# A change to a kernel

A Trainium2 kernel in Tile. Each change is traced through the code before it is run; then its result is given, and at the end why.

## The inputs

From the reference program:

~~~python
D_MODEL = 1024
BATCH = 1
SEQ = 256
DEPTH = 1
N_HEADS = 8
HEAD_DIM = 64
ATTN_WIDTH = N_HEADS * HEAD_DIM
MOBA_BLOCK = 256
MOBA_TOPK = 3
Q_CHUNK = 64
ROPE_THETA = 500000.0
ROT_DIM = HEAD_DIM // 4
CONV_GROUPS = 8
CONV_WIDTH = 512
CONV_K = 3
D_FF = 2816
FFN_CONV_K = 3
GATE_WIDTH = 2 * D_MODEL
IN_WIDTH = 3 * ATTN_WIDTH + 3 * CONV_WIDTH + GATE_WIDTH
DEEPNORM_ALPHA = (2.0 * DEPTH) ** 0.25
DEEPNORM_BETA = (8.0 * DEPTH) ** -0.25
LN_EPS = 1e-5
kernel_name = "hybrid_moba_shortconv_convffn_deepnorm"
_drawn_inputs = setup_inputs
def setup_inputs(seed: int = 0) -> dict:
    key = jax.random.key(seed)
    ks = jax.random.split(key, 16)
    f32 = jnp.float32
    nrm = lambda k, shape, s: jax.random.normal(k, shape, f32) * s
    return {
        "x": jax.random.normal(ks[0], (BATCH, SEQ, D_MODEL), f32),
        "positions": jnp.broadcast_to(jnp.arange(SEQ, dtype=jnp.int32), (BATCH, SEQ)),
        "w_in": nrm(ks[1], (DEPTH, D_MODEL, IN_WIDTH), D_MODEL ** -0.5),
        "b_gate": nrm(ks[2], (DEPTH, GATE_WIDTH), 0.1),
        "w_attn_out": nrm(ks[3], (DEPTH, ATTN_WIDTH, D_MODEL), ATTN_WIDTH ** -0.5),
        "conv_w_mix": nrm(ks[4], (DEPTH, CONV_K, CONV_WIDTH), CONV_K ** -0.5),
        "w_conv_out": nrm(ks[5], (DEPTH, CONV_WIDTH, D_MODEL), CONV_WIDTH ** -0.5),
        "w_o": nrm(ks[6], (DEPTH, D_MODEL, D_MODEL), DEEPNORM_BETA * D_MODEL ** -0.5),
        "ln1_g": 1.0 + nrm(ks[7], (DEPTH, D_MODEL), 0.02),
        "ln1_b": nrm(ks[8], (DEPTH, D_MODEL), 0.02),
        "w_up": nrm(ks[9], (DEPTH, D_MODEL, 2 * D_FF), D_MODEL ** -0.5),
        "conv_w_ffn": nrm(ks[10], (DEPTH, FFN_CONV_K, 2 * D_FF), FFN_CONV_K ** -0.5),
        "w_down": nrm(ks[11], (DEPTH, D_FF, D_MODEL), DEEPNORM_BETA * D_FF ** -0.5),
        "ln2_g": 1.0 + nrm(ks[12], (DEPTH, D_MODEL), 0.02),
        "ln2_b": nrm(ks[13], (DEPTH, D_MODEL), 0.02),
    }
def setup_inputs(seed=0):
    import zlib
    import numpy as np
    out = dict(_drawn_inputs(seed))
    spreads = {}
    factors = {'b_gate': 5.188, 'ln1_g': 2.749, 'ln1_b': 2.867, 'ln2_g': 2.891, 'ln2_b': 2.747}
    for name, (base, spread) in spreads.items():
        noise = np.random.default_rng([zlib.crc32(name.encode()), seed]).standard_normal(out[name].shape)
        drawn = base * np.exp(spread * noise) if base else spread * noise
        out[name] = __import__('jax').numpy.asarray(drawn.astype(out[name].dtype))
    for name, factor in factors.items():
        out[name] = (out[name] * factor).astype(out[name].dtype)
    return out
~~~

## The kernel

This version passes the check below. Parts that the changes do not touch are left out, as marked.

~~~python
import math
from contextlib import ExitStack
import concourse.bass as bass
import concourse.tile as tile
from concourse import mybir
from concourse._compat import with_exitstack
F32 = mybir.dt.float32
F32R = mybir.dt.float32r
BF16 = mybir.dt.bfloat16
I32 = mybir.dt.int32
U16 = mybir.dt.uint16
AF = mybir.ActivationFunctionType
ALU = mybir.AluOpType
P = 128
S = 256
D = 1024
KT = D // P
H = 8
HD = 64
AW = 512
CW = 512
DFF = 2816
NP = DFF // P
ALPHA = 2.0 ** 0.25
EPS = 1e-5
SCALE = 1.0 / math.sqrt(HD)
NEG = -1e30
INV_FREQ = [1.0, 0.1939227432012558, 0.03760603070259094, 0.007292664609849453,
            0.0014142135623842478, 0.00027424818836152554, 5.318295734468848e-05,
            1.0313385246263351e-05]
TWO_PI = 6.283185307179586
PI_LO = 3.1415925
MAGIC = 12582912.0
def two_pi_parts(n, bits):
    parts, rest = [], TWO_PI
    for _ in range(n):
        e = math.floor(math.log2(rest))
        q = 2.0 ** (e - bits + 1)
        c = math.floor(rest / q) * q
        parts.append(c)
        rest -= c
    parts.append(rest)
    return parts
CHUNK = 2048
PIECES = {0: (0, 512, 768, 1280, 1792), 1: (0, 768, 1792), **{c: (0, 1024, 2048) for c in range(36, 41)}}
OFF_B, OFF_C, OFF_H, OFF_G = 3 * AW, 3 * AW + CW, 3 * AW + 2 * CW, 3 * AW + 3 * CW
TAIL = 8
LAST = 4
DOWNS = {3: 2, 4: 1, 5: 2, 6: 2, 7: 1, 8: 2, 9: 2, 10: 2}
def ffn_order():
    out, d = [], 0
    for c in range(NP // 2):
        out.extend(("up", c, v) for v in range(4))
        for _ in range(DOWNS.get(c, 0)):
            out.append(("dn", d, 0))
            d += 1
    out.extend(("dn", i, 0) for i in range(d, NP))
    assert d == NP - TAIL
    return out
def plan():
    chunks, units, first = [], [], {}
    def chunk(*us):
        c, off = len(chunks), 0
        chunks.append([])
        for k, n, blocks in us:
            chunks[c].append(len(units))
            units.append((c, off, k, n, blocks))
            off += k * n
        assert off <= CHUNK
    def mark(name):
        first[name] = len(units)
    def rows(w, k):
        chunk(*[(1, D, [(w, k + u, k + u + 1, 0, D)]) for u in range(2)])
    mark("qkv")
    for k in range(KT):
        chunk((1, S, [("xT", k, k + 1, 0, S)]),
              (2, 512, [("w_in", k, k + 1, 0, 1024)]),
              (1, 512, [("w_in", k, k + 1, 1024, 1536)]))
    for off in (OFF_H, OFF_C, OFF_B):
        mark(off)
        for half in range(2):
            chunk(*[(2, 512, [("w_in", k, k + 1, off, off + 512) for k in (4 * half + 2 * u, 4 * half + 2 * u + 1)])
                    for u in range(2)])
    for nb in range(4):
        mark(("g", nb))
        for half in range(2):
            chunk(*[(2, 512, [("w_in", k, k + 1, OFF_G + nb * 512, OFF_G + nb * 512 + 512)
                              for k in (4 * half + 2 * u, 4 * half + 2 * u + 1)]) for u in range(2)])
    for nh in range(2):
        for nm in ("co", "ao"):
            mark((nm, nh))
            chunk(*[(2, 512, [(nm, k, k + 1, nh * 512, nh * 512 + 512) for k in (2 * u, 2 * u + 1)]) for u in range(2)])
    mark("wo")
    for k in range(0, 8, 2):
        rows("w_o", k)
    order = ffn_order()
    for o in range(0, len(order), 2):
        us = []
        for e, (kind, c, v) in enumerate(order[o:o + 2]):
            if kind == "up":
                first.setdefault(("up", c), len(units) + e)
                us.append((2, 512, [("w_up", k, k + 1, a + (2 * c + i) * P, a + (2 * c + i + 1) * P)
                                    for k in (2 * v, 2 * v + 1) for i in range(2) for a in (0, DFF)]))
            else:
                first["dn", c] = len(units) + e
                us.append((1, D, [("w_dn", c, c + 1, 0, D)]))
        chunk(*us)
    return chunks, units, first
def transfers(chunks, units):
    out, at = [], 0
    for c, us in enumerate(chunks):
        end = units[us[-1]][1] + units[us[-1]][2] * units[us[-1]][3]
        cuts = PIECES.get(c, (0, end))
        assert cuts[-1] == end
        out.append([])
        for a, b in zip(cuts, cuts[1:]):
            out[c].append((a, b, at))
            at += P * (b - a)
    return out
@with_exitstack
def layer_kernel(ctx: ExitStack, tc: tile.TileContext, x, wpack, cpack, b_gate, ln1_g, ln1_b, ln2_g, ln2_b, out):
    nc = tc.nc
    cst = ctx.enter_context(tc.tile_pool(name="cst", bufs=1))
    big = ctx.enter_context(tc.tile_pool(name="big", bufs=1))
    wp = ctx.enter_context(tc.tile_pool(name="wp", bufs=1))
    tmp = ctx.enter_context(tc.tile_pool(name="tmp", bufs=1))
    psum = ctx.enter_context(tc.tile_pool(name="psum", bufs=4, space=bass.MemoryType.PSUM))
    single = ExitStack()
    ps_pool = single.enter_context(tc.tile_pool(name="qk", bufs=2, space=bass.MemoryType.PSUM))
    ctx.enter_context(tc.manual_schedule())
    def acc_bank(name):
        return psum.tile([P, 512], F32, tag="acc", name=name)
    def ps_bank(name):
        return ps_pool.tile([P, 512], F32, tag="ps", name=name)
    def scratch(shape, name, bufs=None, tag="scr"):
        return tmp.tile(shape, F32, tag=tag, name=name, bufs=bufs or 5)
    halves = None
    xr = None
    RAW_BUFS, HL_BUFS = 4, 11
    RAW_HOMES = {4: "d8", 5: "e8", 6: "rows", 7: "x"}
    EARLY = RAW_BUFS + len(RAW_HOMES)
    chunks, plan_units, U = plan()
    blocks = transfers(chunks, plan_units)
    units = [dict(chunk=c, off=off, shape=(k, n), h=None, l=None) for c, off, k, n, _ in plan_units]
    raws = []
    hold = []
    def issue_dma(c):
        c = min([c] + hold)
        while len(raws) <= c and len(raws) < len(chunks):
            i = len(raws)
            if i in RAW_HOMES:
                t = big.tile([P, CHUNK], F32, tag=RAW_HOMES[i], name=f"raw{i}")
            else:
                t = wp.tile([P, CHUNK], F32, tag="raw", name=f"raw{i}", bufs=RAW_BUFS)
            raws.append(t)
            for j, (a, b, off) in enumerate(blocks[i]):
                queue = nc.scalar if i == 0 and j % 2 else nc.sync
                queue.dma_start(t[:, a:b], wpack[off:off + P * (b - a)].rearrange("(p n) -> p n", p=P))
    def issue_ready():
        while len(raws) < len(chunks) and all(units[u]["l"] is not None for u in chunks[len(raws) - RAW_BUFS]):
            n = len(raws)
            issue_dma(n)
            if len(raws) == n:
                return
    def load_xr():
        nonlocal xr
        xr = big.tile([P, 2, D], F32, tag="x", name="xr")
        nc.sync.dma_start(xr, x[0].rearrange("(t p) d -> p t d", p=P))
    LAST_UNITS = [U["dn", i] for i in range(NP - LAST, NP)]
    negmean = cst.tile([P, LAST], F32, name="negmean")
    unread = []
    def alloc(u, part, tag):
        k, n = units[u]["shape"]
        units[u][part] = wp.tile([P, k, n], F32R, tag=tag, name=f"{tag}{u}", bufs=HL_BUFS)
    def split_start(u):
        issue_dma(units[u]["chunk"] + RAW_BUFS - 1)
        alloc(u, "h", "wh")
        alloc(u, "l", "wl")
        return units[u]["h"], units[u]["l"]
    def split_h(u):
        issue_dma(units[u]["chunk"] + RAW_BUFS - 1)
        alloc(u, "h", "wh")
        if u in LAST_UNITS:
            j = LAST_UNITS.index(u)
            if j == 0:
                unread.append(big.tile([P, D], F32, tag="x", name="unread"))
            nc.scalar.activation(unread[0], raw_of(u)[:, 0], AF.Copy, scale=-1.0 / D, accum_out=negmean[:, j:j + 1])
            nc.scalar.activation(units[u]["h"], raw_of(u), AF.Identity, bias=negmean[:, j:j + 1])
        else:
            nc.scalar.activation(units[u]["h"], raw_of(u), AF.Copy)
    def split_l(u):
        alloc(u, "l", "wl")
        if u in LAST_UNITS:
            j = LAST_UNITS.index(u)
            nc.vector.scalar_tensor_tensor(units[u]["l"], raw_of(u), negmean[:, j:j + 1], units[u]["h"].bitcast(F32),
                                           op0=ALU.add, op1=ALU.subtract)
        else:
            nc.vector.tensor_tensor(units[u]["l"], raw_of(u), units[u]["h"].bitcast(F32), op=ALU.subtract)
    def raw_of(u):
        un = units[u]
        k, n = un["shape"]
        return raws[un["chunk"]][:, un["off"]:un["off"] + k * n].rearrange("p (k n) -> p k n", k=k)
    def split_part(u, k0, k1, eng=None):
        un = units[u]
        hl_split(un["h"][:, k0:k1], un["l"][:, k0:k1], raw_of(u)[:, k0:k1], eng)
    def split(u, eng=None):
        if u < len(units) and units[u]["h"] is None:
            split_start(u)
            split_part(u, 0, units[u]["shape"][0], eng)
        elif u < len(units) and units[u]["l"] is None:
            split_l(u)
    def low(l, src, h):
        nc.vector.tensor_tensor(l, src, h.bitcast(F32), op=ALU.subtract)
    def hl_split(h, l, src, eng=None):
        nc.scalar.activation(h, src, AF.Copy)
        (eng or nc.vector).tensor_tensor(l, src, h.bitcast(F32), op=ALU.subtract)
    issue_dma(1)
    warm = acc_bank("warm")
    def warm_up(n):
        some = nc.const_aps.tensor(1.0, (P, P), BF16)
        for i in range(n):
            nc.tensor.matmul(warm[:, 0:P], some, some, start=True, stop=True)
    warm_up(31)
    mask = scratch([P, 512], "mask", tag="fc", bufs=2)
    for c in range(3):
        nc.gpsimd.memset(mask[:, c * P:(c + 1) * P], 0.0)
    nc.gpsimd.affine_select(out=mask[:, 256:384], in_=mask[:, 256:384], compare_op=ALU.is_ge, fill=NEG, base=0,
                            pattern=[[-1, P]], channel_multiplier=1)
    nc.gpsimd.affine_select(out=mask[:, 0:128], in_=mask[:, 0:128], compare_op=ALU.is_ge, fill=NEG, base=0,
                            pattern=[[-1, P]], channel_multiplier=1)
    MASK = [mask[:, 0:128], mask[:, 128:384]]
    PCOL = [slice(0, 128), slice(128, 384)]
    neghalf = cst.tile([P, 1], F32, name="neghalf")
    nc.gpsimd.memset(neghalf, -0.5)
    neghalf2 = cst.tile([P, 1], F32, name="neghalf2")
    ones32 = cst.tile([P, 2], F32, name="ones32")
    nc.gpsimd.memset(ones32, 1.0)
    ones = cst.tile([P, 2], F32R, name="ones")
    invf = cst.tile([P, 8], F32, name="invf")
    for i, f in enumerate(INV_FREQ):
        nc.gpsimd.memset(invf[:, i:i + 1], f)
    consts = cst.tile([P, 146 + 2 * KT], F32, name="consts")
    nc.sync.dma_start(consts, cpack)
    posi = consts[:, 144:146].bitcast(I32)
    LN1G, LN1B = (consts[:, 146 + i * KT:146 + (i + 1) * KT] for i in range(2))
    xT = big.tile([P, KT, 2, S], F32R, tag="xT", name="xT")
    xh, xl = xT[:, :, 0], xT[:, :, 1]
    def w_ffn(tap, j):
        return consts[:, tap * 44 + j:tap * 44 + j + 1]
    def w_mix(tap, j):
        return consts[:, 132 + tap * 4 + j:133 + tap * 4 + j]
    cs = cst.tile([P, 2, 2, 8], F32, name="cs")
    RT = {}
    def rope_tables(part):
        if part == 2:
            nc.scalar.activation(cs, RT["r"], AF.Sin)
            return
        parts = two_pi_parts(6, 4)
        if part == 1:
            n, r = RT["n"], RT["r"]
            for c in parts[1:]:
                nc.vector.scalar_tensor_tensor(r, n, -c, r, op0=ALU.mult, op1=ALU.add)
            nc.vector.tensor_scalar(r[:, 0], r[:, 0], math.pi / 2, None, op0=ALU.add)
            nc.vector.tensor_scalar(r, r, PI_LO, -PI_LO, op0=ALU.min, op1=ALU.max)
            return
        temps = scratch([P, 88], "rope_temps", tag="z", bufs=1)
        posf = temps[:, 0:2]
        nc.vector.tensor_copy(posf, posi)
        ang = temps[:, 2:18].rearrange("p (t i) -> p t i", t=2)
        nc.vector.tensor_tensor(ang, posf[:, :, None].to_broadcast([P, 2, 8]),
                                invf[:, None, :].to_broadcast([P, 2, 8]), op=ALU.mult)
        n = RT["n"] = temps[:, 18:50].rearrange("p (f t i) -> p f t i", f=2, t=2)
        r = RT["r"] = temps[:, 50:82].rearrange("p (f t i) -> p f t i", f=2, t=2)
        for f, ph in ((0, 0.25), (1, 0.0)):
            nc.vector.tensor_scalar(n[:, f], ang, 1.0 / TWO_PI, ph, op0=ALU.mult, op1=ALU.add)
        nc.vector.tensor_scalar(n, n, MAGIC, MAGIC, op0=ALU.add, op1=ALU.subtract)
        for f in range(2):
            nc.vector.scalar_tensor_tensor(r[:, f], n[:, f], -parts[0], ang, op0=ALU.mult, op1=ALU.add)
    def mm3(o, ah, al, bh, bl, start, stop):
        nc.tensor.matmul(o, ah, bh, start=start, stop=False)
        nc.tensor.matmul(o, ah, bl, start=False, stop=False)
        nc.tensor.matmul(o, al, bh, start=False, stop=stop)
    def unit_rows(u, k0, banks, ah, al, first, last, ts=(0, 1)):
        un = units[u]
        nk = un["shape"][0]
        for t in ts:
            for k in range(nk):
                mm3(banks[t], ah[:, k0 + k, t * P:(t + 1) * P], al[:, k0 + k, t * P:(t + 1) * P],
                    un["h"][:, k, :], un["l"][:, k, :], first and k == 0, last and k == nk - 1)
    LA = 4
    MIXW = (0, 0, 0, 0)
    MIXS = (10, 10, 8, 11)
    YH = (5, 6, 7, 8, 8, 9, 10, 10, 11, 11, 12, 13, 13, 14, 14, 15, 16, 17, 17, 18, 18, 18, 18, 18)
    YL = (4, 5, 6, 7, 8, 8, 9, 10, 10, 11, 11, 11, 12, 13, 13, 14, 14, 16, 17, 17, 18, 18, 18, 18)
    QK = [ps_pool.tile([P, 2, AW], F32, tag="qk", name=f"qk{t}") for t in range(2)]
    qkH = qkHT = None
    qkT = big.tile([P, 2, 2, KT, P], F32R, tag="b16", name="qkT")
    vpt = big.tile([P, 3584], F32R, tag="c16", name="vpt")
    vp = vpt[:, 0:2048].rearrange("p (t g n) -> p t g n", t=2, g=4)
    PT = vpt[:, 2048:3584].rearrange("p (a j n) -> p a j n", a=2, j=2)
    aT = yT = None
    def qk_plain(t, m):
        nonlocal qkH
        if qkH is None:
            qkH = big.tile([P, 2, 2, 2 * AW], U16, tag="rows", name="qkH")
        src = QK[t][:, m].bitcast(U16).rearrange("p (h d w) -> p w h d", d=HD, w=2)
        dst = qkH[:, t].rearrange("p w (m h d) -> p w m h d", m=2, d=HD)
        nc.scalar.activation(dst[:, :, m, :, 16:HD], src[:, :, :, 16:HD], AF.Copy)
    def rope(t):
        xv = QK[t].rearrange("p a (h d) -> p (a h) d", d=HD)[:, :, 0:16].rearrange("p h (i f) -> p h i f", i=2)
        a = scratch([P, 16, 2, 8], f"ra{t}")
        b = scratch([P, 16, 2, 8], f"rb{t}")
        co = cs[:, 0, t][:, None, None, :].to_broadcast([P, 16, 2, 8])
        si = cs[:, 1, t][:, None, None, :].to_broadcast([P, 16, 2, 8])
        nc.vector.tensor_tensor(a, xv, co, op=ALU.mult)
        nc.vector.tensor_tensor(b, xv, si, op=ALU.mult)
        nc.vector.tensor_tensor(a[:, :, 0, :], a[:, :, 0, :], b[:, :, 1, :], op=ALU.subtract)
        nc.vector.tensor_tensor(a[:, :, 1, :], a[:, :, 1, :], b[:, :, 0, :], op=ALU.add)
        dst = qkH[:, t].rearrange("p w (h d) -> p w h d", d=HD)[:, :, :, 0:16]
        nc.vector.tensor_copy(dst, a.rearrange("p h i f -> p (h i f)").bitcast(U16).rearrange("p (h d w) -> p w h d", d=16, w=2))
    def qk_transpose(t):
        nonlocal qkHT
        if qkHT is None:
            qkHT = big.tile([P, 2, 16, P], U16, tag="x", name="qkHT")
        nc.sync.dma_start_transpose(qkHT[:, t], qkH[:, t].rearrange("p w n -> p (w n)"))
    QW = {}
    def qk_words(e, t):
        w = QW[e, t] = scratch([P, 2, S], f"qw{e}{t}", tag="pr", bufs=2)
        src = qkHT[:, t].rearrange("p (w m g) q -> p w m (g q)", w=2, m=2)[:, :, :, e * 256:(e + 1) * 256]
        dst = w.rearrange("p m n -> p (m n)").bitcast(U16)
        if STEPS["qwE"][2 * e + t]:
            nc.vector.tensor_copy(dst.rearrange("p (m n w) -> p w m n", m=2, w=2), src)
        else:
            nc.scalar.activation(dst.rearrange("p (m n w) -> p m n w", m=2, w=2), src.rearrange("p w m n -> p m n w"), AF.Copy)
    def qk_part(a, e, t):
        return qkT[:, a, t].rearrange("p (m g) q -> p m (g q)", m=2)[:, :, e * 256:(e + 1) * 256]
    def qk_h(e, t):
        nc.scalar.activation(qk_part(0, e, t), QW[e, t], AF.Copy)
    def qk_l(e, t):
        low(qk_part(1, e, t), QW[e, t], qk_part(0, e, t))
    SB, SM, PR = {}, {}, {}
# ... lines 342 to 354 left out
    def masked(p):
        st = tmp.tile([P, 16], F32, tag="st", name=f"st{p}", bufs=4)
        if p == 2:
            SM["late"] = big.tile([P, 2, 2, 384], F32, tag="rows", name="sm23")
# ... lines 359 to 362 left out
        for t in (1, 0):
            for j in range(2):
                nc.vector.tensor_tensor_reduce(
                    out=sm[:, j, PCOL[t]], in0=SB[p][j][:, t * 256:t * 256 + P * (t + 1)],
                    in1=lows[:, j] if t == 0 else MASK[t], scale=SCALE,
                    scalar=-3.0e38, op0=ALU.add, op1=ALU.max, accum_out=st[:, 2 * t + j:2 * t + j + 1])
        nc.vector.tensor_scalar(st[:, 4:8], st[:, 0:4], -1.0, None, op0=ALU.mult)
        SM[p] = (sm, st)
    def exps(p):
        sm, st = SM[p]
        for t in range(2):
            for j in range(2):
                i = 2 * t + j
                nc.scalar.activation(sm[:, j, PCOL[t]], sm[:, j, PCOL[t]], AF.Exp, bias=st[:, 4 + i:5 + i],
                                     accum_out=st[:, 8 + i:9 + i])
        PR[p] = (sm, st)
    def normalize(p):
        pr, st = PR[p]
        nc.vector.reciprocal(st[:, 12:16], st[:, 8:12])
        for t in range(2):
            for j in range(2):
                i = 2 * t + j
                nc.vector.tensor_scalar(pr[:, j, PCOL[t]], pr[:, j, PCOL[t]], st[:, 12 + i:13 + i], None, op0=ALU.mult)
    def words(p):
        return PR[p][0].rearrange("p j n -> p (j n)").bitcast(U16).rearrange("p (n h) -> p h n", h=2)
    def probs_halves(p):
        nonlocal halves
        if p == 0:
            halves = big.tile([P, 2, 1536], U16, tag="x", name="halves")
        nc.vector.tensor_copy(halves[:, 0].rearrange("p (h n) -> p h n", h=2), words(p))
    def probs_T(p):
        nc.sync.dma_start_transpose(halves[:, 1].rearrange("p (m q) -> p m q", q=P), halves[:, 0])
    def probs_words(p):
        src = halves[:, 1].rearrange("p (h n) -> p h n", h=2)
        if STEPS["wE"][p]:
            nc.vector.tensor_copy(words(p), src)
        else:
            nc.scalar.activation(words(p).rearrange("p h n -> p n h"), src.rearrange("p h n -> p n h"), AF.Copy)
    def probs_h(p):
        nc.scalar.activation(PT[:, 0], PR[p][0], AF.Copy)
    def probs_l(p):
        low(PT[:, 1], PR[p][0], PT[:, 0])
    def attend(p):
        o = PR[p, "o"] = [ps_bank(f"av{p}_{j}").rearrange("p (a s) -> p a s", a=2) for j in range(2)]
        for j in range(2):
            js = slice(j * P, (j + 1) * P)
            nc.tensor.matmul(o[j], vp[:, 0, p, js], PT[:, :, j, 0:256], start=True, stop=False)
            nc.tensor.matmul(o[j][:, :, P:S], vp[:, 1, p, js], PT[:, :, j, 256:384], start=False, stop=True)
    def attend_out(p):
        PR[p, "c"] = [scratch([P, 2, S], f"ac{p}_{j}") for j in range(2)]
        for j in range(2):
            nc.scalar.activation(PR[p, "c"][j][0:HD], PR[p, "o"][j][HD:P], AF.Copy)
    def attend_sum(p):
        c, o = PR[p, "c"], PR[p, "o"]
        for j in range(2):
            nc.vector.tensor_tensor(c[0][j * HD:(j + 1) * HD], o[j][0:HD], c[j][0:HD], op=ALU.add)
        nc.vector.tensor_tensor(c[0][:, 0], c[0][:, 0], c[0][:, 1], op=ALU.add)
    def attend_h(p):
        nonlocal aT
        if aT is None:
            aT = big.tile([P, 4, 2, S], F32R, tag="d8", name="aT")
        nc.scalar.activation(aT[:, p, 0, :], PR[p, "c"][0][:, 0], AF.Copy)
    def attend_l(p):
        low(aT[:, p, 1, :], PR[p, "c"][0][:, 0], aT[:, p, 0, :])
    beside = {}
    def at(u, part, f, *a):
        beside.setdefault(u, {}).setdefault(part, []).append((f, a))
    def at_once(u, part, f, *a):
        beside.setdefault(u, {}).setdefault(part, []).insert(0, (f, a))
    done = {"h": 0, "l": 0}
    SPLIT_LAST = U[("up", 0)] + 2
    def slot(u, products=None):
# ... lines 435 to 440 left out
        while done["h"] <= min(u + ahead[0], SPLIT_LAST):
            if units[done["h"]]["h"] is None:
                split_h(done["h"])
            done["h"] += 1
        for f, a in mine.get("act2", []) + mine.get("first", []):
            f(*a)
        while done["l"] <= min(u + ahead[1], SPLIT_LAST):
# ... lines 448 to 452 left out
    def v_parts(t):
        o = vp[:, t].rearrange("p g (a d) -> p g a d", d=HD)
        return o[:, :, 0:4:2], o[:, :, 1:4:2], banks[2][t].rearrange("p (g j d) -> p g j d", g=4, j=2)
    def evac_v():
        for t in range(2):
            h, _, b = v_parts(t)
            nc.scalar.activation(h, b, AF.Copy)
    def v_low(t):
        h, l, b = v_parts(t)
        low(l, b, h)
    def open_ps():
        nonlocal ps_pool
        single.close()
        ps_pool = single.enter_context(tc.tile_pool(name="ps", bufs=4, space=bass.MemoryType.PSUM))
    C0 = U[OFF_H]
    EARLY_SPLITS = C0 + 6
    STEPS = dict(vl=[3, 0],
# ... lines 470 to 503 left out
    AHEAD = list(zip(STEPS["lah"], STEPS["lal"]))
    def on(engine, step, f, *a):
        u, part = divmod(step, 2)
        at(C0 + u, (("act", "act2"), ("first", "dve"))[engine][part], f, *a)
    for t in range(2):
        at(C0, "first", rope, t)
        at(C0, "first", qk_transpose, t)
    for t in range(2):
        on(1, STEPS["vl"][t], v_low, t)
    at(C0 + 2, "first", open_ps)
    for i in range(4):
        on(STEPS["qwE"][i], STEPS["qw"][i], qk_words, i // 2, i % 2)
# ... lines 516 to 533 left out
    def x_split(k):
        issue_dma(max(k + RAW_BUFS - 1, min(k, RAW_BUFS) + EARLY - 1))
        if k == 1:
            nc.vector.tensor_copy(xh[:, k, :], raws[k][:, 0:S])
            low(xl[:, k, :], raws[k][:, 0:S], xh[:, k, :])
        else:
            hl_split(xh[:, k, :], xl[:, k, :], raws[k][:, 0:S])
    def qkv_split(k):
        if k < KT:
            x_split(k)
            u = U["qkv"] + 3 * k + 1
            if k < 3:
                split_start(u)
                split_part(u, 0, 1)
                split_part(u, 1, 2)
            split(u)
            split(u + 1)
    def qkv_weights(k, m):
        ua, ub = (units[U["qkv"] + 3 * k + 1 + e] for e in range(2))
        return (ub["h"][:, 0, :], ub["l"][:, 0, :]) if m == 2 else (ua["h"][:, m, :], ua["l"][:, m, :])
    banks = [[QK[t][:, m] for t in range(2)] for m in range(2)] + [[acc_bank(f"v{t}") for t in range(2)]]
    def qkv_passes(k, m, ts, ps):
        wh, wl = qkv_weights(k, m)
        for t in ts:
            for p in ps:
                nc.tensor.matmul(banks[m][t], (xl if p == 2 else xh)[:, k, t * P:(t + 1) * P], wl if p == 1 else wh,
                                 start=k == 0 and p == 0, stop=k == KT - 1 and p == 2)
    def low_last(k, m):
        for p in (0, 2, 1):
            qkv_passes(k, m, (0, 1), (p,))
    w0, wh0, wl0 = (a[:, 0] for a in (raw_of(1), *split_start(1)))
    def first_q(c, ps):
        cc = slice(c * 256, c * 256 + 256)
        for p in ps:
            for t in range(2):
                nc.tensor.matmul(banks[0][t][:, cc], (xl if p == 2 else xh)[:, 0, t * P:(t + 1) * P],
                                 (wl0 if p == 1 else wh0)[:, cc], start=c == 0 and p == 0, stop=False)
# ... lines 571 to 579 left out
    for c in range(2):
        cc = slice(c * 256, c * 256 + 256)
        low(wl0[:, cc], w0[:, cc], wh0[:, cc])
        first_q(c, (1,))
    w1, h1, l1 = (a[:, 1] for a in (raw_of(1), units[1]["h"], units[1]["l"]))
    nc.scalar.activation(h1[:, 0:256], w1[:, 0:256], AF.Copy)
    nc.vector.tensor_copy(h1[:, 256:512], w1[:, 256:512])
    low(l1, w1, h1)
    low_last(0, 1)
    w2, h2, l2 = (a[:, 0] for a in (raw_of(2), *split_start(2)))
    nc.scalar.activation(h2[:, 0:256], w2[:, 0:256], AF.Copy)
    nc.vector.tensor_copy(h2[:, 256:512], w2[:, 256:512])
# ... lines 592 to 617 left out
    CB = {}
    z16 = big.tile([P, 4096], U16, tag="e8", name="z16")
    b16 = big.tile([P, 4096], U16, tag="d8", name="b16")
    def planes(a):
        return a.rearrange("p (w n) -> p w n", w=2)
    def h_copy(t):
        CB["z", t] = scratch([P, 512], f"cz{t}")
        nc.scalar.activation(CB["z", t], CB["h"][t], AF.Copy)
    def z_mul(t):
        nc.vector.tensor_tensor(CB["z", t], CB["c"][t], CB["z", t], op=ALU.mult)
    def z_halves(t):
        dst, src = planes(z16[:, t * 1024:(t + 1) * 1024]), CB["z", t].bitcast(U16).rearrange("p (n w) -> p w n", w=2)
        if STEPS["zhE"][t]:
            nc.vector.tensor_copy(dst, src)
        else:
            nc.scalar.activation(dst, src, AF.Copy)
    def turn(t, a):
        nc.sync.dma_start_transpose(a[:, 2048:].rearrange("p (m t q) -> p m t q", t=2, q=P)[:, :, t], a[:, t * 1024:(t + 1) * 1024])
    def turned(a, pr):
        return planes(a[:, 2048:])[:, :, pr * 512:(pr + 1) * 512].rearrange("p w (e s) -> p w e s", e=2)
    def join(eng, dst, src):
        if eng:
            nc.vector.tensor_copy(dst, src)
        else:
            nc.scalar.activation(dst.rearrange("p w e s -> p e s w"), src.rearrange("p w e s -> p e s w"), AF.Copy)
    def conv1(pr):
        z = CB["z", "T", pr] = scratch([P, 2, S + 2], f"z{pr}", tag="z", bufs=1)
        nc.vector.memset(z[:, :, 0:2], 0.0)
        dst = z.rearrange("p e s -> p (e s)").bitcast(U16).rearrange("p (e s w) -> p w e s", e=2, w=2)[:, :, :, 2:S + 2]
        join(STEPS["c1E"][pr], dst, turned(z16, pr))
    def b_halves(t):
        nc.scalar.activation(planes(b16[:, t * 1024:(t + 1) * 1024]), CB["b"][t].bitcast(U16).rearrange("p (n w) -> p w n", w=2), AF.Copy)
        turn(t, b16)
    def b_words(pr):
        CB["b", pr] = scratch([P, 2, S], f"cb{pr}")
        dst = CB["b", pr].rearrange("p e s -> p (e s)").bitcast(U16).rearrange("p (e s w) -> p w e s", e=2, w=2)
        join(STEPS["bjE"][pr], dst, turned(b16, pr))
    def conv2_act(pr, e):
        if e == 0:
            CB["t", pr] = scratch([P, 2, S], f"ct{pr}")
        nc.scalar.activation(CB["t", pr][:, e], CB["z", "T", pr][:, e, 2:S + 2], AF.Copy, scale=w_mix(2, 2 * pr + e))
    def conv2_dve(pr, e):
        z, t = CB["z", "T", pr], CB["t", pr]
        for tap in (1, 0):
            nc.vector.scalar_tensor_tensor(t[:, e], z[:, e, tap:S + tap], w_mix(tap, 2 * pr + e), t[:, e],
                                           op0=ALU.mult, op1=ALU.add)
    def conv3(pr):
        t = CB["t", pr]
        nc.vector.tensor_tensor(t, CB["b", pr], t, op=ALU.mult)
    def conv4_act(pr):
        nonlocal yT
        if yT is None:
            yT = big.tile([P, 4, 2, S], F32R, tag="e8", name="yT")
        nc.scalar.activation(yT[:, 2 * pr:2 * pr + 2, 0, :], CB["t", pr], AF.Copy)
    def conv4_dve(pr):
        low(yT[:, 2 * pr:2 * pr + 2, 1, :], CB["t", pr], yT[:, 2 * pr:2 * pr + 2, 0, :])
# ... lines 674 to 688 left out
    GB = {}
    gates = None
    def bias_load(nb):
        b = GB["bias", nb] = scratch([P, 512], f"bg{nb}", tag="fc", bufs=2)
        nc.sync.dma_start(b, bass.AP(tensor=b_gate.tensor, offset=b_gate.offset + nb * 512, ap=[[0, P], [1, 512]]))
    def gate_part(nb, t):
        return gates[:, t, nb * 512:(nb + 1) * 512]
    def gate_add(nb, t):
        nonlocal gates
        if gates is None:
            gates = big.tile([P, 2, 2 * D], F32, tag="b16", name="gates")
        nc.vector.tensor_tensor(gate_part(nb, t), GB[nb][t], GB["bias", nb], op=ALU.add)
    def gate(nb, t):
        nc.scalar.activation(gate_part(nb, t), gate_part(nb, t), AF.Sigmoid)
    for nb in range(4):
        at(U["g", nb] - (6 if nb < 1 else 3), "dve", bias_load, nb)
        for t in range(2):
            at(U["g", nb] + 4, "first", gate_add, nb, t)
            at(U["g", nb] + 5, ("act", "act2")[t], gate, nb, t)
    for nm, off in (("h", OFF_H), ("c", OFF_C), ("b", OFF_B)):
# ... lines 709 to 712 left out
    def load_ln(tag, name, vectors):
        t = big.tile([P, 2, D], F32, tag=tag, name=name)
        for i, g in enumerate(vectors):
            nc.sync.dma_start(t[:, i, :], bass.AP(tensor=g.tensor, offset=g.offset, ap=[[0, P], [1, D]]))
        return t
    def load_ln1():
        nonlocal ln1
        ln1 = load_ln("rows", "ln1", (ln1_g, ln1_b))
# ... lines 721 to 726 left out
    mT = big.tile([P, 2, KT, S], F32R, tag="c16", name="mT")
    mix16 = big.tile([P, 4, 2, 1024], U16, tag="xT", name="mix16")
    Y0, W0 = U["co", 0], U["wo"]
    M = {}
    def mix_mul(t, nh, e):
        m = M[t, nh, "m", e] = scratch([P, 512], f"m{t}{nh}{e}")
        nc.vector.tensor_tensor(m, gate_part(2 * e + nh, t), M.pop((t, nh, e)), op=ALU.mult)
    def mix_add(t, nh):
        m = M[t, nh, "m", 0]
        nc.vector.tensor_tensor(m, m, M.pop((t, nh, "m", 1)), op=ALU.add)
    def mix_half(t, nh, turned):
        return mix16[:, 2 * t + nh, turned]
    def mix_halves(t, nh):
        nc.scalar.activation(planes(mix_half(t, nh, 0)), M.pop((t, nh, "m", 0)).bitcast(U16).rearrange("p (n w) -> p w n", w=2), AF.Copy)
        nc.sync.dma_start_transpose(mix_half(t, nh, 1).rearrange("p (m q) -> p m q", q=P), mix_half(t, nh, 0))
    def mix_words(t, nh):
        w = M[t, nh, "w"] = scratch([P, 512], f"mw{t}{nh}")
        if MIXW[2 * nh + t]:
            nc.vector.tensor_copy(w.bitcast(U16).rearrange("p (n w) -> p w n", w=2), planes(mix_half(t, nh, 1)))
        else:
            nc.scalar.activation(w.bitcast(U16).rearrange("p (n w) -> p n w", w=2), planes(mix_half(t, nh, 1)).rearrange("p w n -> p n w"), AF.Copy)
    def mix_part(a, t, nh):
        return mT[:, a, 4 * nh:4 * nh + 4, t * P:(t + 1) * P]
    def mix_h(t, nh):
        nc.scalar.activation(mix_part(0, t, nh), M[t, nh, "w"].rearrange("p (j t) -> p j t", t=P), AF.Copy)
    def mix_l(t, nh):
        low(mix_part(1, t, nh), M[t, nh, "w"].rearrange("p (j t) -> p j t", t=P), mix_part(0, t, nh))
    def y_rows(s):
        t, nh, e, v = s // 4 % 2, s // 8, 1 - s // 2 % 2, s % 2
        un, src = units[U[("ao", "co")[e], nh] + v], (aT, yT)[e]
        if v == 0:
            M[t, nh, e] = ps_bank(f"y{t}{nh}{e}")
        for k in range(2):
            mm3(M[t, nh, e], src[:, 2 * v + k, 0, t * P:(t + 1) * P], src[:, 2 * v + k, 1, t * P:(t + 1) * P],
                un["h"][:, k], un["l"][:, k], v == 0 and k == 0, v == 1 and k == 1)
    Y = {}
    def y_at(s, part, f, *a):
        Y.setdefault((s, part), []).append((f, a))
    for i in range(4):
        t, nh = i % 2, i // 2
        y_at(4 * i + 2, "first", mix_mul, t, nh, 1)
        y_at(4 * i + 4, "first", mix_mul, t, nh, 0)
        y_at(4 * i + 4, "first", mix_add, t, nh)
        y_at(4 * i + 4, "post", mix_halves, t, nh)
        y_at(4 * i + MIXS[i], "act" if MIXW[i] == 0 else "first", mix_words, t, nh)
        y_at(4 * i + MIXS[i] + (MIXW[i] == 1), "act", mix_h, t, nh)
        y_at(4 * i + MIXS[i] + 1, "first", mix_l, t, nh)
    def y_slot(s, h, l):
        mine = beside.pop(Y0 + s, {})
        assert s < 4 or not mine
        for f, a in Y.pop((s, "act"), []) + mine.get("act", []):
            f(*a)
        if s == 16:
            hold.append(len(raws) - 1)
        while done["h"] <= h:
            if units[done["h"]]["h"] is None:
                split_h(done["h"])
            done["h"] += 1
        for f, a in mine.get("act2", []) + mine.get("first", []) + Y.pop((s, "first"), []):
            f(*a)
        while done["l"] <= l:
# ... lines 788 to 799 left out
    pairs = ctx.enter_context(tc.tile_pool(name="pairs", bufs=2, space=bass.MemoryType.PSUM))
    def ps_pair(name):
        return pairs.tile([P, 2, 512], F32, tag="pair", name=name)
    def norm_stats(r, stats, pieces):
        mv = tmp.tile([P, 4], F32, tag="mv", name="mv", bufs=4)
        nc.vector.bn_aggr(mv[:, 0:2], stats[:, 0:pieces, :])
        nc.gpsimd.tensor_tensor(mv[:, 3:4], mv[:, 1:2], neghalf, op=ALU.pow)
        return mv
    def norm_apply(o, r, mv, g, b):
        nc.vector.scalar_tensor_tensor(o, r, mv[:, 0:1], g, op0=ALU.subtract, op1=ALU.mult)
        nc.vector.scalar_tensor_tensor(o, o, mv[:, 3:4], b, op0=ALU.mult, op1=ALU.add)
    x1 = big.tile([P, 2, D], F32, tag="d8", name="x1")
    x1T = big.tile([P, KT, 2, S], F32R, tag="xT", name="x1T")
    def with_eps(stats):
        nc.vector.tensor_scalar(stats[:, 0, 2:3], stats[:, 0, 2:3], EPS * D, None, op0=ALU.add)
    def residual(t, nh, bank, res, r, stats, piece, c0, c1):
        nc.vector.scalar_tensor_tensor(r[:, c0:c1], res[:, t, c0:c1], ALPHA, bank[:, c0 - nh * 512:c1 - nh * 512],
                                       op0=ALU.mult, op1=ALU.add)
        nc.vector.bn_stats(stats[:, piece, :], r[:, c0:c1])
        if piece == 0:
            with_eps(stats)
    def wo_rows(k, t, banks, nhs=(0, 1)):
        un = units[U["wo"] + k]
        for nh in nhs:
            mm3(banks[nh], mT[:, 0, k, t * P:(t + 1) * P], mT[:, 1, k, t * P:(t + 1) * P],
                un["h"][:, 0, nh * 512:(nh + 1) * 512], un["l"][:, 0, nh * 512:(nh + 1) * 512], k == 0, k == 7)
    r1 = [xr[:, t] for t in range(2)]
    st1 = [tmp.tile([P, 4, 6], F32, tag="stats", name=f"stats{t}", bufs=2) for t in range(2)]
# ... lines 828 to 837 left out
    mv0 = norm_stats(r1[0], st1[0], 2)
    assert not beside
    nc.scalar.activation(ones, ones32, AF.Copy)
    banks = [acc_bank(f"o1{nh}") for nh in range(2)]
# ... lines 842 to 847 left out
    def x1_half(t, i, turned):
        if t not in X1H:
            X1H[t] = big.tile([P, 2, 2048], U16, tag="e8", name=f"x1h{t}")
        return X1H[t][:, turned, 2 * X1_PIECES[i]:2 * X1_PIECES[i + 1]]
    def norm_part(t, i, between=None, *a):
        cc = slice(X1_PIECES[i], X1_PIECES[i + 1])
        if t == 0:
            norm_apply(x1[:, t, cc], r1[t][:, cc], mv1[t], ln1[:, 0, cc], ln1[:, 1, cc])
        else:
            nc.vector.tensor_scalar(x1[:, t, cc], r1[t][:, cc], mv1[t][:, 0:1], mv1[t][:, 3:4], op0=ALU.subtract, op1=ALU.mult)
        if between:
            between(*a)
        nc.scalar.activation(x1_half(t, i, 0).rearrange("p (w n) -> p w n", w=2),
                             x1[:, t, cc].bitcast(U16).rearrange("p (n w) -> p w n", w=2), AF.Copy)
        nc.sync.dma_start_transpose(x1_half(t, i, 1).rearrange("p (m q) -> p m q", q=P), x1_half(t, i, 0))
    def x1_high(t, i):
        n = X1_PIECES[i + 1] - X1_PIECES[i]
        js = slice(X1_PIECES[i] // P, X1_PIECES[i + 1] // P)
        w = scratch([P, n], f"x1w{t}{i}")
        nc.scalar.activation(w.bitcast(U16).rearrange("p (n w) -> p n w", w=2),
                             x1_half(t, i, 1).rearrange("p (w n) -> p n w", w=2), AF.Copy)
        ts, w = slice(t * P, (t + 1) * P), w.rearrange("p (j t) -> p j t", t=P)
        for j in range(js.start, js.stop) if t else ():
            o = w[:, j - js.start]
            nc.scalar.activation(o, o, AF.Identity, scale=LN1G[:, j:j + 1], bias=LN1B[:, j:j + 1])
        nc.scalar.activation(x1T[:, js, 0, ts], w, AF.Copy)
        return x1T[:, js, 1, ts], w, x1T[:, js, 0, ts]
    FT = {}
    PB = {}
    def f_tile(i):
        g = i // 8
        if g not in FT:
            FT[g] = big.tile([P, 8, 2, S], F32R, tag=("b16", "c16", "b16")[g], name=f"f{g}")
        return FT[g][:, i % 8]
    def ffn1_act(i):
        PB["c", i] = scratch([P, 2, S], f"fc{i}", tag="fc", bufs=2)
        for a, j in ((0, i), (1, NP + i)):
            nc.scalar.activation(PB["c", i][:, a], PB[i][:, a * S:(a + 1) * S], AF.Copy, scale=w_ffn(2, j))
    def ffn1_dve(i):
        pb = PB[i]
        for a, j in ((0, i), (1, NP + i)):
            c = PB["c", i][:, a]
            nc.vector.scalar_tensor_tensor(c[:, 1:S], pb[:, a * S:a * S + S - 1], w_ffn(1, j), c[:, 1:S],
                                           op0=ALU.mult, op1=ALU.add)
            nc.vector.scalar_tensor_tensor(c[:, 2:S], pb[:, a * S:a * S + S - 2], w_ffn(0, j), c[:, 2:S],
                                           op0=ALU.mult, op1=ALU.add)
    def ffn2_act(i):
        PB["s", i] = scratch([P, S], f"fs{i}")
        nc.scalar.activation(PB["s", i], PB["c", i][:, 0], AF.Silu)
    def ffn2_dve(i):
        PB["f", i] = scratch([P, S], f"ff{i}")
        nc.vector.tensor_tensor(PB["f", i], PB.pop(("s", i)), PB.pop(("c", i))[:, 1], op=ALU.mult)
    def ffn3_act(i):
        nc.scalar.activation(f_tile(i)[:, 0, :], PB["f", i], AF.Copy)
    def ffn3_dve(i):
        ft = f_tile(i)
        nc.vector.tensor_tensor(ft[:, 1, :], PB.pop(("f", i)), ft[:, 0, :].bitcast(F32), op=ALU.subtract)
    UT = {}
    def rows_halves(c, t):
        if c not in UT:
            UT[c] = big.tile([P, 4096], U16, tag=("rows", "x")[c % 2], name=f"up16_{c}")
        half = UT[c][:, t * 1024:(t + 1) * 1024]
        nc.scalar.activation(half.rearrange("p (w n) -> p w n", w=2),
                             PB["rows", c][t].bitcast(U16).rearrange("p (n w) -> p w n", w=2), AF.Copy)
        turned = UT[c][:, 2048:4096].rearrange("p (m t q) -> p m t q", t=2, q=P)
        nc.sync.dma_start_transpose(turned[:, :, t], half)
    def rows_words(c, i, eng):
        PB[2 * c + i] = scratch([P, 512], f"pb{2 * c + i}")
        src = UT[c][:, 2048:4096].rearrange("p (w i n) -> p i w n", w=2, i=2)[:, i]
        if eng:
            nc.vector.tensor_copy(PB[2 * c + i].bitcast(U16).rearrange("p (n w) -> p w n", w=2), src)
        else:
            nc.scalar.activation(PB[2 * c + i].bitcast(U16).rearrange("p (n w) -> p n w", w=2), src.rearrange("p w n -> p n w"),
                                 AF.Copy)
    def nothing(*_):
        pass
    def words_act(i):
        if JOIN[i] == 0:
            rows_words(i // 2, i % 2, 0)
    def words_dve(i):
        if JOIN[i] == 1:
            rows_words(i // 2, i % 2, 1)
    def rows_act(c):
        for t in range(2):
            rows_halves(c, t)
    JOIN = {i: 1 for i in range(NP)}
    FFN = ((nothing, nothing), (ffn1_act, ffn1_dve), (ffn2_act, ffn2_dve), (ffn3_act, ffn3_dve),
           (rows_act, nothing), (words_act, words_dve))
    hold.append(units[u0 + 8]["chunk"])
    norm_part(0, 0)
    norm_part(0, 1)
    split_h(u0 + 4)
    for f, a in Y.pop((24, "first")):
        f(*a)
    for nh in range(2):
        for k in range(4, 8):
            wo_rows(k, 1, banks, (nh,))
    norm_part(0, 2)
    split_h(u0 + 5)
    split_l(u0 + 4)
    residual(1, 0, banks[0], xr, r1[1], st1[1], 0, 0, 512)
    low(*x1_high(0, 0))
    low(*x1_high(0, 1))
    split_h(u0 + 3)
    split_l(u0 + 5)
    residual(1, 1, banks[1], xr, r1[1], st1[1], 1, 512, 1024)
    last = x1_high(0, 2)
    mv1.append(norm_stats(r1[1], st1[1], 2))
    low(*last)
    split_h(u0 + 6)
    norm_part(1, 0)
    norm_part(1, 1)
    split_l(u0 + 3)
    norm_part(1, 2, split_h, u0 + 7)
    hold.clear()
    issue_ready()
    split_l(u0 + 6)
    split_l(u0 + 7)
    low(*x1_high(1, 0))
    low(*x1_high(1, 1))
    for i, op in enumerate((ALU.mult, ALU.add)):
        nc.vector.tensor_tensor(x1[:, 1], x1[:, 1], ln1[:, i], op=op)
    def block_rows(c, v, t, bank):
        unit_rows(U[("up", c)] + v, 2 * v, {t: bank}, x1T[:, :, 0], x1T[:, :, 1], v == 0, v == 3, ts=(t,))
    dacc = [[acc_bank(f"d{t}{nh}") for nh in range(2)] for t in range(2)]
    def down(i, ts=(0, 1), nhs=(0, 1)):
        un = units[U["dn", i]]
        ft = f_tile(i)
        for t in ts:
            for nh in nhs:
                mm3(dacc[t][nh], ft[:, 0, t * P:(t + 1) * P], ft[:, 1, t * P:(t + 1) * P],
                    un["h"][:, 0, nh * 512:(nh + 1) * 512], un["l"][:, 0, nh * 512:(nh + 1) * 512],
                    i == 0, i == (NP - 1 if t == 0 else NP - LAST - 1))
    def down_on(i, bank, c0, c1):
        un = units[U["dn", i]]
        ft = f_tile(i)
        for a, w in ((0, "h"), (0, "l"), (1, "h")):
            nc.tensor.matmul(bank, ft[:, a, P:2 * P], un[w][:, 0, c0:c1], start=False, stop=a == 1 and i == NP - 1,
                             skip_group_check=True)
    seq = [("h", (c, v + w, t), U[("up", c)] + v + w) for t in range(2) for v in (0, 2) for c in range(2) for w in range(2)]
    half_steps = len(seq)
    for kind, c, v in ffn_order()[8:]:
        seq.append(("u", (c, v), U[("up", c)] + v) if kind == "up" else ("d" if c < NP - TAIL else "t", c, U["dn", c]))
    tail_from = len(seq) - TAIL
    steps = {}
    def step(k, *stages):
        steps.setdefault(k, []).extend(stages)
    def tile_steps(k, i):
        step(k, (5, i))
        for st in (1, 2, 3):
            step(k + st, (st, i))
    for i, k in enumerate((16, 17, 18, 19)):
        tile_steps(k, i)
    for k, (kind, i, u) in enumerate(seq):
        if kind == "u" and i[1] == 3:
            step(k, (4, i[0]))
            for e in range(2):
                tile_steps(k + (2 if i[0] == NP // 2 - 1 else 3) + e, 2 * i[0] + e)
    seen, ahead_of = [], []
    for kind, i, u in seq:
        if u not in seen:
            seen.append(u)
        ahead_of.append(len(seen))
    done = {}
    def wanted(k, n):
        if k < half_steps:
            return min(16, (9, 9, 10)[k - 5] - (n == LA) if k < 8 else k + 3 - (n == LA))
        return ahead_of[min(len(seq) - 1, k + n)]
    def slot(k, stages):
        if k >= half_steps:
            issue_ready()
        for st, i in stages:
            FFN[st][0](i)
        la = LA + (k >= 18) + (k >= 22) + (k >= 30) + (k >= 56)
        while done["h"] < wanted(k, la + 1):
            split_h(seen[done["h"]])
            done["h"] += 1
        first = k >= tail_from + 2
        for st, i in stages if first else ():
            FFN[st][1](i)
        while done["l"] < wanted(k, la):
            split_l(seen[done["l"]])
            done["l"] += 1
        for st, i in () if first else stages:
            FFN[st][1](i)
    done.update(h=8, l=8)
    for c in range(4):
        issue_dma(units[u0 + 2 * c]["chunk"] + RAW_BUFS - 1)
    PB["rows", 0], PB["rows", 1] = ([ps_pair(f"u{c}_0")[:, 0], acc_bank(f"u{c}_1")] for c in range(2))
    hold.append(units[u0 + 16]["chunk"])
    for k, (kind, i, u) in enumerate(seq[:tail_from]):
        if k == half_steps:
            hold.clear()
        if kind == "h":
            c, v, t = i
            block_rows(c, v, t, PB["rows", c][t])
            if k == 5:
                low(*x1_high(1, 2))
            if k in (8, 9):
                rows_halves(k - 8, 0)
            if t == 1 and v == 3:
                rows_halves(c, 1)
            if k < 5:
                continue
        elif kind == "u":
            c, v = i
            if v == 0:
                pair = ps_pair(f"u{c}")
                PB["rows", c] = [pair[:, t] for t in range(2)]
            for t in range(2):
                block_rows(c, v, t, pair[:, t])
        else:
            down(i)
        slot(k, steps.pop(k, []))
        if k == 40:
            ln2 = load_ln("e8", "ln2", (ln2_g, ln2_b))
    T0 = NP - TAIL
    for k in range(TAIL):
        if k == TAIL - 2:
            down(T0, (1,), (0,))
        down(T0 + k, (0,), (0, 1) if k < TAIL - 2 else (0,))
        slot(tail_from + k, steps.pop(tail_from + k, []))
    assert not steps
    for k in range(TAIL - 2, TAIL):
        down(T0 + k, (0,), (1,))
    for nh in range(2):
        for k in range(1 - nh, TAIL - LAST):
            down(T0 + k, (1,), (nh,))
    sums = tmp.tile([P, 8], F32, tag="sums", name="sums", bufs=1)
    def seed(c, o, bank, cc):
        nc.vector.scalar_tensor_tensor(o, x1[:, 1, cc], ALPHA, bank, op0=ALU.mult, op1=ALU.add, accum_out=sums[:, c:c + 1])
    cols3 = (slice(0, 512), slice(512, 768), slice(768, D))
    pairs = [ps_pair(f"e{c}") for c in range(2)]
    tail_banks = (dacc[1][0], *(pair[:, 0, 0:256] for pair in pairs))
    r0 = x1[:, 0]
    stats = tmp.tile([P, 4, 6], F32, tag="stats", name="rstats", bufs=2)
    for nh in range(2):
        residual(0, nh, dacc[0][nh], x1, r0, stats, nh, nh * 512, nh * 512 + 512)
    mv = norm_stats(r0, stats, 2)
    seed(0, dacc[1][0], dacc[1][0], cols3[0])
    for c in range(2):
        cc = slice(c * 512, (c + 1) * 512)
        norm_apply(r0[:, cc], r0[:, cc], mv, ln2[:, 0, cc], ln2[:, 1, cc])
        if c == 0:
            for e in (1, 2):
                seed(e, tail_banks[e], dacc[1][1][:, 256 * e - 256:256 * e], cols3[e])
            nc.vector.tensor_tensor(sums[:, 3:4], sums[:, 1:2], sums[:, 2:3], op=ALU.add)
            nc.vector.tensor_scalar(sums[:, 4:5], sums[:, 0:1], sums[:, 3:4], -1.0 / D, op0=ALU.add, op1=ALU.mult)
    nc.sync.dma_start(out[0, 0:P, :], r0)
    for bank, cc in zip(tail_banks, cols3):
        for i in range(NP - LAST, NP):
            down_on(i, bank, cc.start, cc.stop)
    res = wp.tile([P, CHUNK], F32, tag="raw", name="res", bufs=RAW_BUFS)
    stats = tmp.tile([P, 4, 6], F32, tag="stats", name="rstats1", bufs=2)
    mv = tmp.tile([P, 4], F32, tag="mv", name="mv", bufs=4)
    def scaled(c):
        nc.vector.scalar_tensor_tensor(res[:, cols3[c]], tail_banks[c], sums[:, 4:5], ln2[:, 0, cols3[c]],
                                       op0=ALU.add, op1=ALU.mult)
    for piece, bank in enumerate((tail_banks[0][:, 0:256], tail_banks[0][:, 256:512], *tail_banks[1:])):
        nc.vector.bn_stats(stats[:, piece, :], bank)
        if piece == 1:
            with_eps(stats)
        if piece in (1, 2):
            scaled(piece - 1)
    nc.vector.bn_aggr(mv[:, 0:2], stats)
    nc.gpsimd.tensor_tensor(mv[:, 3:4], mv[:, 1:2], neghalf, op=ALU.pow)
    scaled(2)
    for cc in (slice(0, 256), slice(256, 640), slice(640, D)):
        nc.vector.scalar_tensor_tensor(res[:, cc], res[:, cc], mv[:, 3:4], ln2[:, 1, cc], op0=ALU.mult, op1=ALU.add)
        nc.sync.dma_start(out[0, P:2 * P, cc], res[:, cc])
_INS = ['x', 'b_gate', 'ln1_g', 'ln1_b', 'ln2_g', 'ln2_b']
def packed(inputs):
    import numpy as np
    f = {k: np.asarray(v) for k, v in inputs.items()}
    mats = dict(xT=f["x"][0].T, w_in=f["w_in"][0], ao=f["w_attn_out"][0], co=f["w_conv_out"][0], w_o=f["w_o"][0],
                w_up=f["w_up"][0], w_dn=f["w_down"][0])
    chunks, units, _ = plan()
    rows = np.zeros((len(chunks), P, CHUNK), np.float32)
    for c, off, k, n, blocks in units:
        for w, k0, k1, c0, c1 in blocks:
            m = (k1 - k0) * (c1 - c0)
            rows[c, :, off:off + m] = mats[w][k0 * P:k1 * P, c0:c1].reshape(k1 - k0, P, c1 - c0).transpose(1, 0, 2).reshape(P, m)
            off += m
    wpack = np.concatenate([rows[c, :, a:b].ravel() for c, cuts in enumerate(transfers(chunks, units)) for a, b, _ in cuts])
    cpack = np.concatenate([f["conv_w_ffn"][0].reshape(3, 2 * NP, P).transpose(2, 0, 1).reshape(P, 6 * NP),
                            f["conv_w_mix"][0].reshape(3, 4, P).transpose(2, 0, 1).reshape(P, 12),
                            f["positions"][0].astype(np.int32).reshape(2, P).T.copy().view(np.float32),
                            f["ln1_g"].reshape(KT, P).T, f["ln1_b"].reshape(KT, P).T], axis=1)
    return dict(wpack=wpack, cpack=np.ascontiguousarray(cpack))
def kernel(**inputs):
    import numpy as np
    import concourse.bacc as bacc
    from concourse.bass_utils import run_bass_kernel_spmd
    nc = bacc.Bacc("TRN2", target_bir_lowering=False, num_devices=1, dynamic_dma_scratch_size=256)
    arrays, aps = {}, {}
    for name, a in {**{n: np.ascontiguousarray(inputs[n]) for n in _INS}, **packed(inputs)}.items():
        arrays[f"in_{name}"] = a
        aps[name] = nc.dram_tensor(f"in_{name}", a.shape, mybir.dt.from_np(a.dtype), kind="ExternalInput").ap()
    o = nc.dram_tensor("out_0", (1, S, D), F32, kind="ExternalOutput").ap()
    with tile.TileContext(nc) as tc:
        layer_kernel(tc, *(aps[n] for n in ("x", "wpack", "cpack", "b_gate", "ln1_g", "ln1_b", "ln2_g", "ln2_b")), o)
    r = run_bass_kernel_spmd(nc, [arrays], core_ids=[0])
    return r.results[0]["out_0"]
~~~

## The check

Each version is built for the chip and then run in the instruction-level simulator with its race detector on. The run must end, and the outputs must be finite and agree with the reference within bounds. A version can fail by a data race, a semaphore race, a deadlock, NaN or inf, wrong values, a read of memory that it has not written, or a refusal by the build. The simulator fills memory that was never written with NaN and refuses most reads of bytes that still belong to an earlier tile. Tile gives a tile its slot at its first write; tiles of one tag take their slots in the order in which the code first writes them, while other ready work may be reordered; a deadlock over slots is found when the kernel is built.

## Change 1, to the kernel above

~~~diff
--- before.py
+++ after.py
@@ -182,12 +182,14 @@
         alloc(u, "h", "wh")
         if u in LAST_UNITS:
             j = LAST_UNITS.index(u)
-            if j == 0:
-                unread.append(big.tile([P, D], F32, tag="x", name="unread"))
-            nc.scalar.activation(unread[0], raw_of(u)[:, 0], AF.Copy, scale=-1.0 / D, accum_out=negmean[:, j:j + 1])
             nc.scalar.activation(units[u]["h"], raw_of(u), AF.Identity, bias=negmean[:, j:j + 1])
         else:
             nc.scalar.activation(units[u]["h"], raw_of(u), AF.Copy)
+        if u + 1 in LAST_UNITS:
+            j = LAST_UNITS.index(u + 1)
+            if j == 0:
+                unread.append(big.tile([P, D], F32, tag="x", name="unread"))
+            nc.scalar.activation(unread[0], raw_of(u + 1)[:, 0], AF.Copy, scale=-1.0 / D, accum_out=negmean[:, j:j + 1])
     def split_l(u):
         alloc(u, "l", "wl")
         if u in LAST_UNITS:
@@ -1022,7 +1024,7 @@
         while done["h"] < wanted(k, la + 1):
             split_h(seen[done["h"]])
             done["h"] += 1
-        first = k >= tail_from + 2
+        first = k >= tail_from
         for st, i in stages if first else ():
             FFN[st][1](i)
         while done["l"] < wanted(k, la):
~~~

### Trace

1. The hunks.
 - Hunk 1 (`split_h`): the `unread` tile (`big`, tag "x", one slot) and the ACT pass writing `unread[0]` and `negmean[:, j]` move from the call for unit u to the end of the call for unit u-1. The pass now reads `raw_of(u + 1)`.
 - Hunk 2 (the second `slot`): `first` becomes true from `tail_from` rather than `tail_from + 2`. At two slots the DVE stages then precede the `split_l` loop.

2. Who writes `negmean[:, j]` before its first read? `DOWNS` sums to 14, so `ffn_order` closes with dn 14..21, and `LAST_UNITS` (dn 18..21) are the last four consecutive units. The calls for dn17, 18, 19, 20 fill columns 0..3. `split_h` of dn18 reads column 0 after the dn17 call wrote it, and dn21 reads column 3 after dn20. The call for dn21 finds u+1 outside the list. All four columns have a writer ahead of their reader.

3. Does `raw_of(u + 1)` exist by then? `order` has 66 entries; dn17 is position 61, the second unit of its chunk, and dn18 is position 62, in the next chunk. `issue_dma(units[u]["chunk"] + RAW_BUFS - 1)` reaches three chunks further, and `hold.clear()` ran at `half_steps`. The raw slot reused for dn18's chunk belonged to positions 54 and 55, seq indices 62 and 63. Closed pending slot numbers: their `split_l` must be emitted earlier, which step 4 lets one check.

4. Slot numbers by hand. `half_steps` = 16, and order index 8 is k = 16. Up blocks: c2 at 16-19, c3 at 20-23 (dn 24, 25), c4 at 26-29 (30), c5 at 31-34 (35, 36), c6 at 37-40 (41, 42), c7 at 43-46 (47), c8 at 48-51 (52, 53), c9 at 54-57 (58, 59), c10 at 60-63 (64, 65). Then dn14..21 at 66..73, so `tail_from` = 66. For k >= 56, `la` = 8; `wanted(k, la + 1)` is `ahead_of[k + 9]`, so h of index j is emitted in slot j-9 and l in slot j-8. dn17 (69) gets h in slot 60, dn18 (70) in slot 61. For indices 62 and 63 `la` was still 7, giving l in slots 55 and 56, before 60; step 3 closes.

5. Who holds tag "x" when `unread` is first written? `UT[c]` uses `("rows", "x")[c % 2]`; the last odd c is 9. `rows_act(9)` is stage (4, 9) at k = 57. Its readers are `rows_words(9, 0)` and `rows_words(9, 1)`, stages (5, 18) and (5, 19), set by `tile_steps(57 + 3 + e, 18 + e)` at k = 60 and 61. `JOIN` is 1 for all, so both are DVE copies. `big` has `bufs=1`, so the first write of `unread` must wait for the DVE copy (5, 19) of slot 61.

6. Can that copy run while ACT waits? `steps[61]` was filled as (1, 18) by `tile_steps(60, 18)`, then (5, 19). `first` is false at 61, so DVE gets: `split_l(dn17)`, `ffn1_dve(18)`, then `rows_words(9, 1)`. `ffn1_dve(18)` updates `c[:, 1:S]` in place, written by `ffn1_act(18)`, an ACT instruction of slot 61.
 The old order on ACT in slot 61 was `ffn1_act(18)`, then `split_h(dn18)` with the `unread` pass, so the wait had `ffn1_act(18)` ahead of it. In the new order the `unread` pass sits at the end of `split_h(dn17)` in slot 60, ahead of `ffn1_act(18)`.

7. The cycle: ACT `unread` write waits for DVE `rows_words(9, 1)`; that is behind DVE `ffn1_dve(18)`; that waits for ACT `ffn1_act(18)`; that is behind the `unread` write. The Trainium skill's TensorE page states that ACT and DVE queues are strict FIFO, so neither engine steps past its blocked instruction. The code is under `tc.manual_schedule()`, which leaves the written order in force. No schedule timing opens this loop.

8. Hunk 2. In slot 65 `wanted(65, 8)` is `ahead_of[73]`, the last unit, so every `split_l` is already emitted. At slots 66 and 67 the l loop is empty, and the DVE order does not change.

9. Operands: the moved activation keeps its SBUF tiles, F32 types and `accum_out`; `[P, D]` against `raw_of(u + 1)[:, 0]` of shape `[P, 1024]` agrees. Nothing is illegal there.

10. Weighing: values and raw reads hold, and hunk 2 is inert. The slot cycle over tag "x" in slots 60 and 61 is certain and is met at build time, before any value is computed. The forecast is a deadlock.

Verdict before the run: it deadlocks (chance of passing: 4 in 100).

### Result

The version deadlocked.

~~~text
DeadlockException: Deadlock detected!
Tile unread_2945 (needed by I-2946, InstActivation from kernel.py::192) is waiting for a slot of tag 'x' of pool 'big' (bufs=1); all of that tag's slots are held by up16_9_2882.
If the tiles on a line above must be live at the same time, raise bufs= for their tag or give some of them another tag.
  line 1149, in kernel: with tile.TileContext(nc) as tc:
~~~

## Trying a fix

Steps 5 to 7 found this: `unread_2945`, needed by activation I-2946, waits for `up16_9_2882` on tag 'x' (bufs=1). Column 0's pass must follow `ffn1_act(18)`, so only it returns to dn18's own call; columns 1 to 3 can stay one call ahead.

~~~diff
--- before.py
+++ after.py
@@ -183,11 +183,12 @@
         if u in LAST_UNITS:
             j = LAST_UNITS.index(u)
+            if j == 0:
+                unread.append(big.tile([P, D], F32, tag="x", name="unread"))
+                nc.scalar.activation(unread[0], raw_of(u)[:, 0], AF.Copy, scale=-1.0 / D, accum_out=negmean[:, j:j + 1])
             nc.scalar.activation(units[u]["h"], raw_of(u), AF.Identity, bias=negmean[:, j:j + 1])
         else:
             nc.scalar.activation(units[u]["h"], raw_of(u), AF.Copy)
-        if u + 1 in LAST_UNITS:
+        if u in LAST_UNITS[:-1]:
             j = LAST_UNITS.index(u + 1)
-            if j == 0:
-                unread.append(big.tile([P, D], F32, tag="x", name="unread"))
             nc.scalar.activation(unread[0], raw_of(u + 1)[:, 0], AF.Copy, scale=-1.0 / D, accum_out=negmean[:, j:j + 1])
     def split_l(u):
~~~

The first write of `unread` now follows `ffn1_act(18)` on ACT in slot 61, so DVE can finish `ffn1_dve(18)` and `rows_words(9, 1)` and free tag "x". Columns 1 to 3 are still summed one call early. The new risk is the earlier read of dn20's raw chunk in slot 62, but the `split_l` calls that free its buffer fall in slots 56 and no later than 57. No tile or space is added, so a pass is likely. Chance of passing: 93 in 100.

The patched version passed the check.

The run confirms that the build orders this version and that its values hold; the patched version was not run on a chip. The patch cures the fault and gives up the early sum for column 0. "must follow" is too strong: it holds for `unread` in tag "x" and the printed DVE order. Emitting `rows_words(9, 1)` before `ffn1_dve(18)` is another place to mend, untested.

## Why change 1 failed

The first write of a tile in a one-slot tag waits for the last use of the slot's holder, so nothing that this use depends on may stand behind that write in its engine's queue. That a slot is taken at the first write comes from the check's text; in-order ACT and DVE queues come from the Trainium skill. Before the change the write stood in dn18's own call, behind the ACT instruction that the DVE queue needed.

On a chip. The build stops while the instructions are being ordered, so no program exists and nothing reaches a chip.

The trace in hindsight. The forecast of a deadlock was right, and steps 5 to 7 decided it. The message confirms the waiting tile, the tag and the holder; the rest of the cycle is recounted from the code, and the pass of the patched version, which moves only column 0's pass back, agrees with it. One remark in step 4 is false: for index 63 `la` was not still 7, since it is already 8 in slot 56, where that `split_l` is emitted; the slots 55 and 56 are right and the conclusion stands. Step 7's claim that `tc.manual_schedule()` "leaves the written order in force" rests on the name, though both results agree with it. Step 8 holds by recount: after slot 65 no `split_l` is left, so the second hunk changes no order. The patched version keeps that hunk and passes, but no run tested it alone.

To carry over. When a change moves the first write of a tile earlier on an engine's queue, find the last use of the tile whose slot it takes, and check whether that use, or anything it waits for directly or through the queue ahead of it, is now queued behind the moved write.
